# A change to a kernel

A Trainium2 kernel in Tile. Each change is traced through the code before it is run; then its result is given, and at the end why.

## The inputs

From the reference program:

~~~python
D_MODEL = 2048
BATCH = 1
SEQ = 256
DEPTH = 2
GRID_W = 64
CTX_LEN = 256
EPS = 1e-6
NA_HEADS = 16
NA_HEAD_DIM = 128
NA_WIDTH = NA_HEADS * NA_HEAD_DIM
NA_KH = 8
NA_KW = 16
SSD_HEAD_DIM = 64
SSD_WIDTH = D_MODEL
SSD_HEADS = SSD_WIDTH // SSD_HEAD_DIM
SSD_GROUPS = 8
SSD_HPG = SSD_HEADS // SSD_GROUPS
SSD_STATE = 128
SSD_CONV = 5
SSD_CHUNK = 128
SSD_XBC = SSD_WIDTH + 2 * SSD_GROUPS * SSD_STATE
SC_WIDTH = D_MODEL
SC_CONV = 3
MIX_WIDTH = NA_WIDTH + SSD_WIDTH
COL_Q = 0
COL_GATE_A = COL_Q + NA_WIDTH
COL_Z = COL_GATE_A + NA_WIDTH
COL_K = COL_Z + SSD_WIDTH
COL_V = COL_K + NA_WIDTH
COL_XBC = COL_V + NA_WIDTH
COL_DT = COL_XBC + SSD_XBC
EVEN_IN = COL_DT + 2 * SSD_HEADS
ODD_IN = 4 * SC_WIDTH
N_EVEN = (DEPTH + 1) // 2
N_ODD = DEPTH // 2
DEPTH_2 = 1
CHUNK = 64
Q_BLOCK = 128
HEAD_DIM = 128
D_MIX = D_MODEL
D_SB = D_MIX // 2
D_CH = D_MIX - D_SB
N_HEADS_SB = D_SB // HEAD_DIM
N_HEADS_CH = D_CH // HEAD_DIM
LEFT_CHUNKS = 8
BAND = LEFT_CHUNKS + 1
REL_CLIP = 256
def setup_inputs(seed=0):
    out = dict(first_inputs(seed))
    for name, value in second_inputs(seed + 1).items():
        if name != "x":
            out[name + "_2"] = value
    return out
def setup_inputs(seed=0):
    import zlib
    import numpy as np
    out = dict(_drawn_inputs(seed))
    spreads = {}
    factors = {'ctx': 2.874,
     'ssd_conv_b': 7.522,
     'ssd_d': 7.229,
     'ssd_norm_g': 4.451,
     'q_norm_g': 8.0,
     'k_norm_g': 8.0,
     'na_rpb': 8.0,
     'norm_g_2': 6.776,
     'q_norm_g_2': 8.0,
     'k_norm_g_2': 8.0,
     'rel_bias_2': 8.0}
    for name, (base, spread) in spreads.items():
        noise = np.random.default_rng([zlib.crc32(name.encode()), seed]).standard_normal(out[name].shape)
        drawn = base * np.exp(spread * noise) if base else spread * noise
        out[name] = jnp.asarray(drawn.astype(out[name].dtype))
    for name, factor in factors.items():
        out[name] = (out[name] * factor).astype(out[name].dtype)
    return out
~~~

## The kernel

This version passes the check below. Parts that the changes do not touch are left out, as marked.

~~~python
from collections import deque
from contextlib import ExitStack
from itertools import cycle
import concourse.bass as bass
import concourse.tile as tile
from concourse import mybir
from concourse._compat import with_exitstack
F32 = mybir.dt.float32
F32R = mybir.dt.float32r
ACTF = mybir.ActivationFunctionType
ALU = mybir.AluOpType
AXL = mybir.AxisListType
D = 2048
S = 256
KT = D // 128
EPS = 1e-6
NEG = -1e30
Q0, GA0, Z0, K0, V0, XBC0, DT0 = 0, 2048, 4096, 6144, 8192, 10240, 14336
@with_exitstack
def two_blocks(
    ctx: ExitStack,
    tc: tile.TileContext,
# ... lines 23 to 51 left out
):
    nc = tc.nc
    w_in = w_in[0]
    cst = ctx.enter_context(tc.tile_pool(name="cst", bufs=1))
    wk = ctx.enter_context(tc.tile_pool(name="wk", bufs=1))
    dram = ctx.enter_context(tc.tile_pool(name="dram", bufs=1, space=bass.MemoryType.DRAM))
    psp = ctx.enter_context(tc.tile_pool(name="psp", bufs=1, space=bass.MemoryType.PSUM))
    ACC, AUX = 5, 3
    def acc():
        return psp.tile([128, 512], F32, tag="acc", bufs=ACC, name="acc")
    def aux():
        return psp.tile([128, 512], F32, tag="aux", bufs=AUX, name="aux")
    TAGS = {"w8": (8, 2), "y8": (8, 4), "q4": (4, 1), "g4": (4, 1), "pa": (2, 2),
            "a2": (2, 2), "b2": (2, 2), "c2": (2, 2), "d2": (2, 2), "p2": (2, 2), "ac": (2, 1),
            "t1": (1, 2), "u1": (1, 2), "x1": (2, 2), "jk": (0.5, 1)}
    def work(shape, tag, dtype=F32):
        return wk.tile(shape, dtype, tag=tag, bufs=TAGS[tag][1], name=tag)
    def tap(name, ap):
        if taps is not None and name in taps:
            nc.sync.dma_start(out=taps[name], in_=ap)
    def act(out, in_, func=ACTF.Identity, **kw):
        nc.scalar.activation(out=out, in_=in_, func=func, **kw)
    def tt(out, a, b, op, eng=None):
        (eng or nc.vector).tensor_tensor(out=out, in0=a, in1=b, op=op)
    def ts(out, a, s1, op0, s2=None, op1=None):
        if op1 is None:
            nc.vector.tensor_scalar(out=out, in0=a, scalar1=s1, scalar2=None, op0=op0)
        else:
            nc.vector.tensor_scalar(out=out, in0=a, scalar1=s1, scalar2=s2, op0=op0, op1=op1)
    def stt(out, a, s, b, op0, op1):
        nc.vector.scalar_tensor_tensor(out=out, in0=a, scalar=s, in1=b, op0=op0, op1=op1)
    def flat(t):
        return t.rearrange("p a b -> p (a b)")
    def mm(o, lhsT, rhs, start=True, stop=True):
        nc.tensor.matmul(out=o, lhsT=lhsT, rhs=rhs, start=start, stop=stop, skip_group_check=True)
    def tr(o, src, idn=None):
        nc.tensor.transpose(out=o, in_=src, identity=ident if idn is None else idn)
    ADD, SUB, MUL, MAX = ALU.add, ALU.subtract, ALU.mult, ALU.max
    ident = cst.tile([128, 128], F32, name="ident")
    ones_r = cst.tile([128, 128], F32R, name="ones_r")
    ones = ones_r.bitcast(F32)
    mhalf = cst.tile([128, 16], F32, name="mhalf")
# ... lines 94 to 98 left out
    zer_one = cst.tile([128, 3], F32, name="zer_one")
    nc.gpsimd.memset(zer_one, 0.0)
    nc.gpsimd.memset(zer_one[:, 1:2], 1.0)
    def sel(name, keep, step, cm, op, fill, base=0):
        t = cst.tile([128, 128], F32, name=name)
        nc.gpsimd.memset(t, keep)
        nc.gpsimd.affine_select(out=t, in_=t, pattern=[[step, 128]], compare_op=op, fill=fill, base=base, channel_multiplier=cm)
        return t
    nc.gpsimd.affine_select(out=ident, in_=ident, pattern=[[-1, 128]], compare_op=ALU.not_equal, fill=1.0, base=0, channel_multiplier=1)
# ... lines 108 to 111 left out
    NR = 0
# ... lines 113 to 118 left out
        for i, nm in enumerate(names):
# ... lines 120 to 123 left out
    vecs = cst.tile([128, NR], F32, name="vecs")
    x8 = [work([128, D], "y8") for _ in range(4)]
    def vcol(name, k=0, n=1):
        b = col_of[name] + k
        return vecs[:, b:b + n]
    cond = cst.tile([128, KT, 2], F32, name="cond")
    row_t = {}
    def load_rows(i):
        beg, end = ends[i - 1] if i else 0, ends[i]
        rt = work([end - beg, 128], ("t1", "c2", "u1", "u1", "jk")[i])
        for r0, ap, n in rows:
            a, b = max(r0, beg), min(r0 + n, end)
            if a < b:
                load = (nc.scalar if i == 1 else nc.sync).dma_start(out=rt[a - beg:b - beg, :], in_=ap[a - r0:b - r0, :])
                if i > 1:
                    tc.keep_in_program_order(load)
        row_t[i] = rt
    def turn_rows(i):
        beg, end = ends[i - 1] if i else 0, ends[i]
        rt = row_t[i]
        ps = aux()
        tr(ps[:, 0:end - beg], rt, ident[0:end - beg, 0:end - beg])
        nc.vector.tensor_copy(out=vecs[:, beg:end], in_=ps[:, 0:end - beg])
    load_rows(0)
    turn_rows(0)
    th = work([128, 32], "t1")
    act(th, vcol("c", 0, 32), ACTF.Tanh, scale=0.5)
    stt(th, th, 1.0, vcol("c", 0, 32), ADD, MUL)
    ts(cond, th.rearrange("p (j k) -> p k j", j=2), 0.5, MUL)
    def rstd_of(dst, ss, n, inv):
        v = wk.tile([128, 16], F32, tag="rs", bufs=4, name="rsv")
        ts(v[:, 0:n], ss, inv, MUL, EPS, ADD)
        tt(dst, v[:, 0:n], mhalf[:, 0:n], ALU.pow, nc.gpsimd)
    def load_raw(W, kt0, n, col0, ncol):
        raw = wk.tile([128, n, ncol], F32, tag="raw", bufs=4, name="raw")
        nc.sync.dma_start(out=raw, in_=W[kt0 * 128:(kt0 + n) * 128, col0:col0 + ncol].rearrange("(k p) c -> p k c", p=128))
        return raw
    def split(raw, shape, tag, bufs):
        h = wk.tile(shape, F32R, tag=tag + "h", bufs=bufs, name=tag + "h")
        l = wk.tile(shape, F32R, tag=tag + "l", bufs=bufs, name=tag + "l")
        nc.scalar.copy(out=h, in_=raw)
        tt(l, raw, h.bitcast(F32), SUB)
        return h, l
    gqk = cst.tile([128, 1], F32, name="gqk")
    gqk2 = cst.tile([128, 1], F32, name="gqk2")
    load_rows(1)
    turn_rows(1)
    def later_rows():
        for i in range(2, len(ends)):
            turn_rows(i)
        stt(gqk, vcol("q_g"), 128.0 ** -0.5, vcol("k_g"), MUL, MUL)
        stt(gqk2, vcol("q_g2"), 128.0 ** -0.5, vcol("k_g2"), MUL, MUL)
        for nm, n in (("conv_w", 160), ("conv_b", 32)):
            ts(vcol(nm, 0, n), vcol(nm, 0, n), 0.5, MUL)
    def token_norms():
        for j in range(4):
            src = (x if j < 2 else con)[0]
            nc.sync.dma_start(out=x8[j], in_=src[(j % 2) * 128:(j % 2) * 128 + 128, :])
        ss0 = cst.tile([128, 4], F32, name="ss0")
        rs0 = cst.tile([128, 4], F32, name="rs0")
        junk = work([128, D], "w8")
        for j in range(4):
            act(junk, x8[j], ACTF.Square, accum_out=ss0[:, j:j + 1])
            rstd_of(rs0[:, j:j + 1], ss0[:, j:j + 1], 1, 1.0 / D)
            ts(x8[j], x8[j], rs0[:, j:j + 1], MUL)
    class Tile_:
        def __init__(self, W, kt0, n, col0, ncol, use, split_=True, before=None, after=None, steps=1):
            self.src, self.use_, self.split_ = (W, kt0, n, col0, ncol), use, split_
            self.before, self.after, self.steps = before, after, steps
        raw = None
        def load(self):
            if self.raw is None:
                self.raw = load_raw(*self.src)
        def prep(self):
            self.w = split(self.raw, list(self.raw.shape), "w", 3) if self.split_ else self.raw
        def use(self):
            self.use_(self.w)
            self.raw = self.w = None
    class Pair(Tile_):
        def __init__(self, tag, kt0, n, col0, use):
            super().__init__(ada_w[0], kt0, n, col0, 512 // n, use, split_=False)
            self.tag = tag
        def load(self):
            W, kt0, n, col0, ncol = self.src
            if TAGS.get(self.tag, (4, 1))[0] == 2:
                self.raw = [work([128, 512], self.tag) for _ in range(2)]
            else:
                t = wk.tile([128, 2, 512], F32, tag="raw", bufs=4, name="raw") if self.tag == "raw" else work([128, 2, 512], self.tag)
                self.raw = [t[:, 0], t[:, 1]]
            for i in range(2):
                if n == 4:
                    src = W[kt0 * 128:(kt0 + 4) * 128, i * D + col0:i * D + col0 + ncol].rearrange("(k p) c -> p k c", p=128)
                else:
                    src = W[(kt0 + i) * 128:(kt0 + i + 1) * 128, 0:2 * D].rearrange("p (w c) -> p w c", w=2)[:, :, col0:col0 + ncol]
                nc.sync.dma_start(out=self.raw[i].rearrange("p (a c) -> p a c", c=ncol), in_=src)
    class Stacked(Tile_):
        def prep(self):
            self.w = w = wk.tile(list(self.raw.shape), F32R, tag="wh", bufs=3, name="wh")
            nc.scalar.copy(out=w[:, :, 0:64], in_=self.raw[:, :, 64:128])
            tt(w[:, :, 64:128], self.raw[:, :, 64:128], w[:, :, 0:64].bitcast(F32), SUB)
    LOADS, SPLITS, ROWS_AT = 10, 2, 74
    ADA_RING = ("a2", "raw", "b2", "pa", "raw", "p2")
    PARTS = {"k": list(range(0, 17, 2)), "v": list(range(0, 17, 2)), "q": [0, 4, 16], "g": [0, 16]}
    SLABS = [(1, "", ()), (1, "", ())] + [(2, "kv", (2, 6))] * 7
    AFTER, READY = "qqkv", 2
    LAST1, LAST2 = (256, 256), (256, 256)
    X_AT = 2
    urgent, normal = deque(), deque()
    def step(q, n=1):
        while q and n:
            try:
                next(q[0])
                n -= 1
            except StopIteration:
                q.popleft()
    def drain(q):
        while q:
            step(q)
    def run(items):
        for i in range(-LOADS, len(items)):
            if i == X_AT - LOADS:
                token_norms()
                for it in ahead:
                    it.load()
            if i == ROWS_AT:
                for r in range(2, len(ends)):
                    load_rows(r)
            if i == ROWS_AT + 8:
                later_rows()
            if i + LOADS < len(items):
                items[i + LOADS].load()
            if 0 <= i + SPLITS < len(items):
                items[i + SPLITS].prep()
            if i < 0:
                continue
            it = items[i]
            if it.before:
                it.before()
            it.use()
            if it.after:
                it.after()
            step(urgent, 1)
            step(normal, it.steps)
    def product(kind, W, kts, col0, ncol, ps, A, k_first, k_last, before=None, after=None, steps=1, n=None):
        n = n or 1024 // ncol
        kts = list(kts)
        items = []
        def use_of(grp):
            def use(w):
                wh, wl = w
                for j, p in enumerate(ps()):
                    for q, k in enumerate(grp):
                        ah, al = A(k)
                        st, sp = k == k_first, k == k_last
                        if kind == "N":
                            o, t0 = p
                            sl = slice(t0, t0 + 128)
                            mm(o, ah[:, sl], wh[:, q], st, False)
                            mm(o, ah[:, sl], wl[:, q], False, False)
                            mm(o, al[:, sl], wh[:, q], False, sp)
                        else:
                            o, b0, t0, t1 = p
                            sl = slice(j * 128, j * 128 + 128)
                            mm(o, wh[:, q, sl], ah[:, t0:t1], st and b0, False)
                            mm(o, wh[:, q, sl], al[:, t0:t1], False, False)
                            mm(o, wl[:, q, sl], ah[:, t0:t1], False, sp)
            return use
        for i in range(0, len(kts), n):
            grp = kts[i:i + n]
            items.append(Tile_(W, grp[0], len(grp), col0, ncol, use_of(grp), steps=steps))
        items[0].before, items[-1].after = before, after
        return items
    def once(make):
        got = []
        def get():
            if not got:
                got.append(make())
            return got[0]
        return get
    def nps(toks, ncol=512):
        return once(lambda: [(acc()[:, 0:ncol], 128 * k) for k in toks])
    def tps(nb):
        def make():
            tl = [acc() for _ in range(nb // 2)]
            return [(tl[b // 2][:, (b % 2) * 256:(b % 2) * 256 + 256], b % 2 == 0, 0, 256) for b in range(nb)]
        return once(make)
    def bps(nb):
        return once(lambda: [(acc(), True, 0, 512) for _ in range(nb)])
    def banks(ps):
        return [bass.AP(p[0].tensor, p[0].offset, [list(p[0].ap[0]), [1, 512]]) for p in ps()[::2]]
    ada = {}
    for nm in ("sh0", "sc0"):
        ada[nm] = cst.tile([128, KT, 2], F32, name=nm)
    for nm in ("sh1", "sc1"):
        ada[nm] = cst.tile([128, KT], F32, name=nm)
    gates, held = {}, []
    A0 = cst.tile([128, KT, 2], F32, name="A0")
    cond4 = work([128, 4, 32], "ac")
    nc.gpsimd.memset(cond4, 0.0)
    nc.gpsimd.tensor_copy(out=cond4[:, :, 0:2], in_=cond[:, 0:4])
    sel4 = cst.tile([128, 2], F32, name="sel4")
    nc.gpsimd.memset(sel4, 0.0)
    for q in range(4):
        nc.gpsimd.affine_select(out=sel4, in_=sel4, pattern=[[-1, 2]], compare_op=ALU.not_equal, fill=1.0, base=-32 * q, channel_multiplier=1)
    hT = [None] * KT
    def A_h(k):
        return hT[k]
    def modulated(ps, scale_col, shift_col):
        n = len(scale_col)
        h = work([128, n * 256], "c2")
        for j in range(n):
            sl = slice(j * 256, j * 256 + 256)
            if shift_col is None:
                act(h[:, sl], ps[:, sl], scale=scale_col[j])
            else:
                act(h[:, sl], ps[:, sl], scale=scale_col[j], bias=shift_col[j])
        return split(h, [128, n * 256], "a", 16)
    ADA_TAGS = cycle(ADA_RING)
    def ada0_slab(s, nk):
        box = {}
        n = nk * 128
        def use_of(i):
            def use(raw):
                if i == 0:
                    box["ps"] = aux()
                    box["raw"] = []
                box["raw"] += raw
                if i % nk < nk - 1:
                    return
                k0 = i // nk * 4
                for q in range(4):
                    k = k0 + q
                    lhsT, m = (cond4[:, q], 32) if k0 == 0 else (cond[:, k], 2)
                    if nk == 1:
                        for w in range(2):
                            mm(box["ps"][q * 32:q * 32 + m, w * n:w * n + n], lhsT, box["raw"][w][:, q * n:q * n + n], k0 == 0 and w == 0, k0 == 12)
                    else:
                        mm(box["ps"][q * 32:q * 32 + m], lhsT, box["raw"][q], k0 == 0, k0 == 12)
                box["raw"] = []
                if k0 == 12:
                    urgent.append(finish())
            return use
        def finish():
            row = work([128, 2 * n], "d2")
            act(row, box["ps"][:, 0:2 * n], ACTF.Copy)
            yield
            ps = aux()
            for b in range(2 * nk):
                mm(ps[:, b * 2:b * 2 + 2], row[:, b * 128:b * 128 + 128], sel4)
            ks = slice(s, s + nk)
            two = lambda ap: ap.unsqueeze(2).to_broadcast([128, nk, 2])
            for w, nm in enumerate(("sh0", "sc0")):
                tt(ada[nm][:, ks], ps[:, w * nk * 2:(w + 1) * nk * 2].rearrange("p (k j) -> p k j", j=2), two(vcol("b_" + nm, s, nk)), ADD)
            stt(A0[:, ks], ada["sc0"][:, ks], 1.0, two(vcol("ng0", s, nk)), ADD, MUL)
            for k in range(s, s + nk):
                ps = aux()
                for j in range(4):
                    tr(ps[:, j * 128:j * 128 + 128], x8[j][:, k * 128:k * 128 + 128])
                hT[k] = modulated(ps, [A0[:, k, j:j + 1] for j in range(2)], [ada["sh0"][:, k, j:j + 1] for j in range(2)])
                yield
        return [Pair(next(ADA_TAGS), i * 4 // nk, 4 // nk, s * 128, use_of(i)) for i in range(4 * nk)]
    def ada_later(layer, part, nm):
        gate = part == 2
        def use_of(blk, q, box):
            def use(raw):
                if q == 0:
                    box["a"] = a = work([128, 512], "ac")
                    if gate:
                        nc.gpsimd.memset(a, 0.0)
                        nc.sync.dma_start(out=a[0:1], in_=ada_b[layer:layer + 1, 2 * D + blk * 512:2 * D + blk * 512 + 512])
                a = box["a"]
                for k2 in range(2):
                    k = q * 2 + k2
                    if k == 0 and not gate:
                        ts(a, raw[:, k2], cond[:, k, 0:1], MUL)
                    else:
                        stt(a, raw[:, k2], cond[:, k, 0:1], a, MUL, ADD)
                if q == 7:
                    (held if nm == "g0" and blk == 0 else urgent).append(close(blk, a))
            return use
        def close(blk, a):
            yield
            ps = aux()
            if gate:
                if nm not in gates:
                    gates[nm] = work([128, 4, 512], "w8")
                h, l = [work([128, 512], "a2", F32R) for _ in range(2)]
                nc.scalar.copy(out=h, in_=a)
                tt(l, a, h.bitcast(F32), SUB)
                yield
                mm(ps, ones_r, h, True, False)
                mm(ps, ones_r, l, False, True)
                act(gates[nm][:, blk], ps, ACTF.Copy)
            else:
                for b in range(4):
                    mm(ps[:, b:b + 1], a[:, b * 128:b * 128 + 128], ones[:, 0:1])
                tt(ada[nm][:, blk * 4:blk * 4 + 4], ps[:, 0:4], vcol("b_" + nm, blk * 4, 4), ADD)
            yield
        blocks = []
        for blk in range(4):
            box = {}
            blocks.append([Tile_(ada_w[layer], q * 2, 2, part * D + blk * 512, 512, use_of(blk, q, box), split_=False, steps=0) for q in range(8)])
        return blocks
    def mixed(items, more, every):
        out_ = []
        for i, it in enumerate(items):
            out_.append(it)
            if more and i % every == every - 1:
                out_.append(more.pop(0))
        return out_
    nwin = cst.tile([128, 64], F32, name="nwin")
    nc.gpsimd.memset(nwin, 0.0)
    for hf in range(2):
        m = nwin[64 * hf:64 * hf + 64]
        nc.gpsimd.affine_select(out=m[:, 0:48], in_=m[:, 0:48], pattern=[[1, 48]], compare_op=ALU.is_ge, fill=NEG, base=8 - 63, channel_multiplier=1)
        nc.gpsimd.affine_select(out=m[:, 16:64], in_=m[:, 16:64], pattern=[[-1, 48]], compare_op=ALU.is_ge, fill=NEG, base=7 - 16 + 63, channel_multiplier=-1)
    up_eq = sel("up_eq", 1.0, 1, -1, ALU.is_ge, 0.0)
    dn_eq = sel("dn_eq", 1.0, -1, 1, ALU.is_ge, 0.0)
    up_st = sel("up_st", 1.0, 1, -1, ALU.is_gt, 0.0)
    dn_st = sel("dn_st", 1.0, -1, 1, ALU.is_gt, 0.0)
    neg_dn = sel("neg_dn", 0.0, 1, -1, ALU.is_ge, NEG)
    neg_up = sel("neg_up", 0.0, -1, 1, ALU.is_ge, NEG)
    ntri = sel("ntri", -1.0, -1, 1, ALU.is_ge, 0.0)
    nones = cst.tile([128, 128], F32, name="nones")
    nc.gpsimd.memset(nones, -1.0)
    yT = []
    def y_tile(kt):
        while kt // 8 >= len(yT):
            yT.append(work([128, 8, 256], "y8"))
        return yT[kt // 8][:, kt % 8, :]
    def y_pairs(hs):
        def get(p):
            if p not in hs:
                t = yT[p // 4][:, (p % 4) * 2:(p % 4) * 2 + 2, :]
                hs[p] = split(flat(t), [128, 512], "a", 16)
            return hs[p]
        def A(k):
            return tuple(t[:, (k % 2) * 256:(k % 2) * 256 + 256] for t in get(k // 2))
        A.get = get
        return A
    def reversed_blocks(ap, n):
        return bass.AP(ap.tensor, ap.offset + n - 1, [list(ap.ap[0]), [n, 256 // n], [-1, n]])
    def softmax_rows(sc, nm):
        rsum = wk.tile([128, 1], F32, tag="rsum", bufs=4, name="rsum")
        act(sc, sc, ACTF.Exp, bias=nm, accum_out=rsum)
        rr = wk.tile([128, 1], F32, tag="rr", bufs=4, name="rr")
        nc.vector.reciprocal(out=rr, in_=rsum)
        ts(sc, sc, rr, MUL)
    def scored(parts):
        mx = -3.0e38
        for dst, ps, bias in parts:
            m = wk.tile([128, 1], F32, tag="mx", bufs=4, name="mx")
            nc.vector.tensor_tensor_reduce(out=dst, in0=ps, in1=bias, scale=1.0, scalar=mx, op0=ADD, op1=MAX, accum_out=m)
            mx = m
        nm = wk.tile([128, 1], F32, tag="nmx", bufs=4, name="nmx")
        ts(nm, mx, -1.0, MUL)
        return nm
    def head_normed(dst, ps, scale=1.0):
        ssq = wk.tile([128, 4], F32, tag="ssq", bufs=4, name="ssq")
        r4 = wk.tile([128, 4], F32, tag="r4", bufs=4, name="r4")
        if ps is not None:
            act(dst, ps, ACTF.Copy, scale=scale)
        for h in range(4):
            jk = work([128, 128], "jk")
            act(jk, dst[:, h * 128:h * 128 + 128], ACTF.Square, accum_out=ssq[:, h:h + 1])
        rstd_of(r4, ssq, 4, 1.0 / 128)
        d3 = dst.rearrange("p (h e) -> p h e", h=4)
        tt(d3, d3, r4.unsqueeze(2).to_broadcast([128, 4, 128]), MUL)
    def silu_T(dst, ps):
        act(dst, ps, ACTF.Tanh, scale=0.5)
        stt(dst, dst, 1.0, ps, ADD, MUL)
        ts(dst, dst, 0.5, MUL)
    def na_items(g):
        t = {}
        kp, vp, qp, gp = nps(range(4)), nps(range(4)), nps(range(2)), tps(4)
        def k_done():
            t["k"] = work([128, 4, 512], "w8")
            for j in range(4):
                head_normed(t["k"][:, j], kp()[j][0])
        def v_done():
            t["v"] = work([128, 4, 512], "y8")
            for j in range(4):
                act(t["v"][:, j], vp()[j][0], ACTF.Copy)
        def q_done():
            t["q"] = work([128, 2, 512], "q4")
            for j in range(2):
                head_normed(t["q"][:, j], qp()[j][0])
        def g_done():
            t["g"] = work([128, 4, 256], "g4")
            for b, bank in enumerate(banks(gp)):
                silu_T(flat(t["g"][:, 2 * b:2 * b + 2]), bank)
            na_heads(g, t)
# ... lines 516 to 519 left out
    def na_heads(g, t):
        for h4 in range(4):
            normal.append(na_head(g * 4 + h4, h4, t["k"], t["v"], t["q"], t["g"]))
    def na_parts():
        t = {}
        def k_done(bk):
            for i, bank in enumerate(bk):
                d = t["k"][:, i]
                if PARTS["k"] != [0, 16]:
                    tt(d, bank, d, ADD)
                else:
                    act(d, bank, ACTF.Copy)
                head_normed(d, None)
        def q_done(bk):
            for i, bank in enumerate(bk):
                d = t["q"][:, i]
                if len(PARTS["q"]) > 2:
                    tt(d, bank, d, ADD)
                else:
                    act(d, bank, ACTF.Copy)
                head_normed(d, None)
        def v_done(bk):
            part = t["v"]
            t["v"] = work([128, 4, 512], "y8")
            for i, bank in enumerate(bk):
                tt(t["v"][:, i], bank, part[:, i], ADD)
        def g_done(bk):
            for i, bank in enumerate(bk):
                d = flat(t["g"][:, 2 * i:2 * i + 2])
                if len(PARTS["g"]) > 2:
                    tt(bank, bank, d, ADD)
                silu_T(d, bank)
            na_heads(0, t)
# ... lines 553 to 569 left out
        for nm, kind, col0, make, shape, tag, done in (
                ("k", "N", K0, lambda: nps(range(4)), [128, 4, 512], "w8", k_done),
                ("q", "N", Q0, lambda: nps(range(2)), [128, 2, 512], "q4", q_done),
                ("v", "N", V0, lambda: nps(range(4)), [128, 4, 512], "w8", v_done),
                ("g", "T", GA0, lambda: tps(4), [128, 4, 256], "g4", g_done)):
# ... lines 575 to 606 left out
        def scores(t):
            ps = aux()
            tq = slice(t * 128, t * 128 + 128)
            mm(ps, qh[:, tq], kh, True, False)
            mm(ps, qh[:, tq], kl, False, False)
            mm(ps, ql[:, tq], kh, False, True)
            s = work([128, 512], "a2")
            o = 128 * (1 - t)
            nm = scored([(s[:, 0:256], ps[:, 0:256], b[:, o:o + 256]),
                         (s[:, 256:512], ps[:, 256:512], zer_one[:, 0:1].to_broadcast([128, 256]))])
            softmax_rows(s, nm)
            sc.append(s)
        def turned(t):
            ps = aux()
            for j in range(4):
                tr(ps[:, j * 128:j * 128 + 128], sc[t][:, j * 128:j * 128 + 128])
            p = work([128, 512], "p2")
            act(p, ps, ACTF.Copy)
            pT.append(p)
# ... lines 626 to 645 left out
            def use(w):
                if i == 0:
                    box["ps"] = acc()
                ps = box["ps"]
                for q in range(8):
                    k = i * 8 + q
                    ah, al = A_h(k)
                    mm(ps, w[:, q], ah, k == 0, False)
                    mm(ps[0:64], w[:, q, 0:64], al, False, k == 15)
                if i == 1:
                    normal.append(ssd_dt(ps))
            return use
        return [Stacked(w_in, i * 8, 8, DT0 - 64, 128, use_of(i)) for i in range(2)]
    def ssd_dt(pd):
# ... lines 660 to 667 left out
        na = cst.tile([128, 64], F32, name="na")
# ... lines 669 to 675 left out
        dt = cst.tile([128, 4, 64], F32, name="dt")
# ... lines 677 to 697 left out
        F, B = slice(0, 32), slice(32, 64)
        ncs = cst.tile([128, 2, 64], F32, name="ncs")
        ecs = cst.tile([128, 2, 64], F32, name="ecs")
        etot = cst.tile([128, 2, 64], F32, name="etot")
        te = cst.tile([128, 4, 64], F32, name="te")
        cs_d = dram.tile([2, 64, 128], F32, name="cs_d")
# ... lines 704 to 731 left out
        dsk = cst.tile([128, 32], F32, name="dsk")
        nc.scalar.dma_start(out=dsk, in_=ssd_d[0].partition_broadcast(128))
        sd.update(dt=dt, ncs=ncs, ecs=ecs, etot=etot, te=te, cs_d=cs_d, dsk=dsk)
        yield
    def conv_silu(dst, ps, blk, nseq):
        src = work([128, nseq, 256], "pa")
        act(src, ps.rearrange("p (s t) -> p s t", s=nseq), ACTF.Copy)
        u = work([128, nseq, 256], "a2")
        act(u, src, scale=vcol("conv_w", 64 + blk), bias=vcol("conv_b", blk))
        for k in (0, 1, 3, 4):
            o, i = max(0, 2 - k), max(0, k - 2)
            n = 256 - abs(k - 2)
            stt(u[:, :, o:o + n], src[:, :, i:i + n], vcol("conv_w", k * 32 + blk), u[:, :, o:o + n], MUL, ADD)
        act(dst, u, ACTF.Tanh)
        stt(dst, dst, 1.0, u, ADD, MUL)
    def tr4(dst, src):
        ps = aux()
        for j in range(4):
            tr(ps[:, j * 128:j * 128 + 128], src[:, j * 128:j * 128 + 128])
        act(dst, ps.rearrange("p (j q) -> p j q", j=4), ACTF.Copy)
    def conv_turned(ps, blk, tag, dst):
        t = work([128, 2, 256], tag)
        conv_silu(t, ps, blk, 2)
        return t, lambda: tr4(dst, flat(t))
    def ssd_items(sg_i):
        t = dict(BT=[], CT=[])
        xp, zp, cp, bp = bps(4), nps(range(2)), tps(2), bps(2)
        def x_chain():
            turns = []
            for b in range(4):
                turns.append(conv_turned(xp()[b][0], sg_i * 4 + b, "d2", t["xN"][:, :, b * 128:b * 128 + 128])[1])
                yield
                if b:
                    turns[b - 1]()
                yield
            yield
            turns[3]()
            yield
        def x_done():
            t["xN"] = work([128, 4, 512], "w8")
            urgent.append(x_chain())
        def z_done():
            t["sz"] = work([128, 2, 512], "g4")
            for j in range(2):
                silu_T(t["sz"][:, j], zp()[j][0])
        def c_chain():
            for b in range(2):
                cT = work([128, 1, 256], "t1")
                conv_silu(cT, cp()[b][0], 24 + sg_i * 2 + b, 1)
                t["CT"].append(cT)
            yield
# ... lines 783 to 796 left out
        def b_done():
            t["bN"] = work([128, 2, 4, 128], "q4")
            urgent.append(b_chain())
        return [product("T", w_in, range(16), XBC0 + sg_i * 512, 512, xp, A_h, 0, 15, after=x_done),
                product("N", w_in, range(16), Z0 + sg_i * 512, 512, zp, A_h, 0, 15, after=z_done),
                product("T", w_in, range(16), XBC0 + 3072 + sg_i * 256, 256, cp, A_h, 0, 15, after=lambda: urgent.append(c_chain())),
                product("T", w_in, range(16), XBC0 + 2048 + sg_i * 256, 256, bp, A_h, 0, 15, after=b_done)]
    def ssd_scan(sg_i, gi, BT, BN, CT, xN, sz):
# ... lines 805 to 809 left out
        def weighted(*jd):
            xw = work([128, 2, 256], "x1")
            for i, (j, d) in enumerate(jd):
                tt(r4(xw[:, i]), r4(xs[:, j]), bc(sd["te"][:, j, hd(d)]), MUL, nc.gpsimd)
            return xw
        def decays(q):
            E = []
# ... lines 817 to 820 left out
                for r in range(4):
                    o = d * 32 + g * 4 + r
                    act(e[:, r], e[:, r], ACTF.Exp, bias=sd["ncs"][:, q, o:o + 1])
                tt(e, e, bc(sd["dt"][:, q, hd(d)], 128), MUL)
                E.append(e)
            tt(E[0], E[0], E[1], ADD, nc.gpsimd)
            return E
        E = decays(0)
        st = [work([128, 2, 256], "p2") for _ in range(2)]
        xw = [weighted((2, d), (3, d)) for d in range(2)]
        yield
        ps = aux()
        for d in range(2):
            for j in range(2):
                mm(ps[:, d * 256:d * 256 + 256], BN[:, 2 + j], xw[d][:, j], j == 0, j == 1)
        act(flat(st[0]), ps, ACTF.Copy)
        xw = weighted((0, 0), (1, 1))
        yield
        ps = aux()
        for d in range(2):
            mm(ps[:, d * 256:d * 256 + 256], BN[:, d], xw[:, d])
            hn = st[1][:, d]
            tt(r4(hn), r4(st[0][:, d]), bc(sd["etot"][:, d, hd(d)]), MUL)
            tt(hn, hn, ps[:, d * 256:d * 256 + 256], ADD)
        for q in range(2):
            sl = slice(q * 128, q * 128 + 128)
            py = aux()
            mm(py[:, 0:128], flat(BT)[:, sl], flat(CT)[:, sl])
            w = E[0]
            tt(w, w, py[:, 0:128].unsqueeze(1).to_broadcast([128, 4, 128]), MUL)
            yield
            pi = aux()
            for d in range(2):
                mm(pi[:, d * 256:d * 256 + 256], flat(CT)[:, sl], st[0 if q == d else 1][:, d])
            it = flat(E[1]).rearrange("p (d r e) -> p d r e", d=2, r=4)
            ev = sd["ecs"][:, q].rearrange("p (d h) -> p d h", d=2)[:, :, g * 4:g * 4 + 4]
            tt(it, pi.rearrange("p (d r e) -> p d r e", d=2, r=4), ev.unsqueeze(3).to_broadcast([128, 2, 4, 64]), MUL)
            y = work([128, 256], "u1")
            tt(r4(y), r4(xs[:, q]), bc(sd["dsk"][:, g * 4:g * 4 + 4]), MUL, nc.gpsimd)
            tt(r4(y), r4(y), it[:, 0], ADD, nc.gpsimd)
            yield
            for r in range(4):
                mm(py[:, 256 + r * 64:320 + r * 64], w[:, r], xs[:, q, r * 64:r * 64 + 64])
            tt(y, y, py[:, 256:512], ADD)
            tt(r4(y), r4(y), it[:, 1], ADD)
            tap(f"y{g}_{q}", y)
            tt(y, y, sz[:, q, gi * 256:gi * 256 + 256], MUL)
            ssq = wk.tile([128, 1], F32, tag="ssg", bufs=4, name="ssg")
            rg = wk.tile([128, 1], F32, tag="rg", bufs=4, name="rg")
            act(it[:, 0].rearrange("p r e -> p (r e)"), y, ACTF.Square, accum_out=ssq)
            rstd_of(rg, ssq, 1, 1.0 / 256)
            ts(y, y, rg, MUL)
            if q == 0:
                E = decays(1)
            yield
            yield
            ps = aux()
            for b in range(2):
                tr(ps[:, b * 128:b * 128 + 128], y[:, b * 128:b * 128 + 128])
            for b in range(2):
                act(y_tile(16 + g * 2 + b)[:, sl], ps[:, b * 128:b * 128 + 128], ACTF.Copy, scale=vcol("ssd_g", g * 2 + b))
        yield
    def out_items(W, nkt, A, evac, parts, before_part=None, behind=None, last=(512,)):
        items = []
        allk = [k for p in parts for k in p]
        k0, k1 = allk[0], allk[-1]
        cols_ = [(0, 512), (512, 512), (1024, 512)]
        for n in last:
            cols_.append((sum(cols_[-1]), n))
        for groups in (cols_[:2], *([g] for g in cols_[2:])):
            ps = {g: nps(range(2), g[1]) for g in groups}
            for pi, part in enumerate(parts if len(groups) > 1 else [allk]):
                for g in groups:
                    new = product("N", W, part, *g, ps[g], A, k0, k1)
                    if g[0] == 0 and before_part and pi in before_part:
                        new[0].before = before_part[pi]
                    if pi == len(parts) - 1 or len(groups) == 1:
                        def done(g=g, ps=ps, i=cols_.index(g)):
                            for j in range(2):
                                evac(i, slice(g[0], sum(g)), j, ps[g]()[j][0])
                            if behind:
                                urgent.append(behind(*g))
                        new[-1].after = done
                    items += new
        return items
    def residual(gate, src, dst, ss):
        def evac(i, sl, j, ps):
            if gate is not None:
                t = work([128, sl.stop - sl.start], "c2")
                tt(t, ps, flat(gates[gate])[:, sl], MUL)
                ps = t
            d = dst(j, sl)
            tt(d, ps, src(j, sl), ADD)
            if ss is not None:
                act(t, d, ACTF.Square, accum_out=ss[:, j, i:i + 1])
            return d
        return evac
    def next_h(xs, ss, name, scale, shift):
        tot = cst.tile([128, 2], F32, name="tot" + name)
        r = cst.tile([128, 2], F32, name="r" + name)
        hs = []
        def prepare():
            nc.vector.reduce_sum(out=tot, in_=ss, axis=AXL.X)
            rstd_of(r, tot, 2, 1.0 / D)
            for b4 in range(4):
                xn = work([128, 2, 512], "w8")
                for j in range(2):
                    ts(xn[:, j], xs()[j][:, b4 * 512:b4 * 512 + 512], r[:, j:j + 1], MUL)
                for b2 in range(2):
                    ps = aux()
                    for b in range(2):
                        for j in range(2):
                            tr(ps[:, b * 256 + j * 128:b * 256 + j * 128 + 128], xn[:, j, (b2 * 2 + b) * 128:(b2 * 2 + b) * 128 + 128])
                    k = b4 * 4 + b2 * 2
                    hs.append(modulated(ps, [scale(k), scale(k + 1)], None if shift is None else [shift(k), shift(k + 1)]))
        return prepare, lambda k: tuple(t[:, (k % 2) * 256:(k % 2) * 256 + 256] for t in hs[k // 2])
    def scaled_h(xs, ss, name, scale):
        box, hs = {}, [None] * 8
        def columns(col0, ncol):
            yield
            for p in range(col0 // 256, (col0 + ncol) // 256):
                ps = aux()
                for b in range(2):
                    for j in range(2):
                        tr(ps[:, b * 256 + j * 128:b * 256 + j * 128 + 128], xs()[j][:, (2 * p + b) * 128:(2 * p + b) * 128 + 128])
                hs[p] = modulated(ps, [scale(2 * p), scale(2 * p + 1)], None)
                yield
        def factors():
            tot = cst.tile([128, 2], F32, name="tot" + name)
            box["r"] = r = cst.tile([128, 2], F32, name="r" + name)
            nc.vector.reduce_sum(out=tot, in_=ss, axis=AXL.X)
            rstd_of(r, tot, 2, 1.0 / D)
            yield
            rb = work([128, 2, 128], "t1")
            for j in range(2):
                ts(rb[:, j], ones, r[:, j:j + 1], MUL)
            yield
            ps = aux()
            for j in range(2):
                mm(ps[:, j * 128:j * 128 + 128], rb[:, j], ident)
            box["R"] = work([128, 256], "u1")
            act(box["R"], ps[:, 0:256], ACTF.Copy)
            yield
        return columns, factors, box, lambda k: tuple(t[:, (k % 2) * 256:(k % 2) * 256 + 256] for t in hs[k // 2])
    items = []
    first = na_parts()
    ahead = first["k"][:1]
    s = 0
    for nk, names, at in SLABS:
        sl_ = ada0_slab(s, nk)
        for i, (nm, p) in enumerate(zip(names, at)):
            sl_.insert(p + i, first[nm].pop(0))
        items += sl_
        s += nk
    assert s == 16
    for i, nm in enumerate(AFTER):
        it = first[nm].pop(0)
        if i == READY:
            it.before = lambda: drain(urgent)
        items.append(it)
    v1, g1 = first["q"], first["g"]
    more = sum(ada_later(1, 0, "sh1") + ada_later(1, 1, "sc1"), [])
    gate_blocks = ada_later(0, 2, "g0")
    more += gate_blocks.pop(0)
    EVERY = (1, 1, 2, 2)
    items += mixed(v1, more, 1) + mixed(g1, more, 2)
    items += dt_items()
    for g in range(1, 4):
        grp = na_items(g)
        for it, every in zip(grp, EVERY):
            items += mixed(it, more, every)
    assert not more
    for s_i in range(4):
        items += sum(ssd_items(s_i), [])
    x1 = []
    def x_src(j, sl):
        t = work([128, sl.stop - sl.start], "d2")
        nc.scalar.dma_start(out=t, in_=x[0][j * 128:j * 128 + 128, sl])
        return t
    def x1_dst(j, sl):
        if not x1:
            x1.extend(work([128, D], "y8") for _ in range(2))
        return x1[j][:, sl]
    ya, yb = list(range(16)), list(range(16, 32))
    ss1 = cst.tile([128, 2, 3 + len(LAST1)], F32, name="ss1")
    def all_first():
        drain(urgent)
        drain(normal)
        for i, y in enumerate(yT):
            tap(f"yT{i}", y)
    new = out_items(w_out[0], 32, y_pairs({}), residual("g0", x_src, x1_dst, ss1), [ya, yb], {1: all_first}, last=LAST1)
    new[1].before = lambda: urgent.extend(held)
    more = sum(gate_blocks, [])
    items += mixed(new, more, 2)
    assert not more
    A1 = cst.tile([128, KT], F32, name="A1")
    prep1, h1 = next_h(lambda: x1, ss1, "1", lambda k: A1[:, k:k + 1], lambda k: ada["sh1"][:, k:k + 1])
    def start_sc():
        for j in range(2):
            tap(f"x1_{j}", x1[j])
        stt(A1, ada["sc1"], 1.0, vcol("ng1", 0, 16), ADD, MUL)
        prep1()
        yT.clear()
        y_tile(15)
    more = sum(ada_later(1, 2, "g1"), [])
    for j in range(4):
        t = {}
        cgp, hvp, ggp, bgp = tps(4), tps(4), tps(4), tps(4)
        def cg_done(cgp=cgp, t=t):
            t["cg"] = [work([128, 2, 256], "b2") for _ in range(2)]
            for b, bank in enumerate(banks(cgp)):
                act(flat(t["cg"][b]), bank, ACTF.Copy)
        def hv_done(hvp=hvp, t=t, j=j):
            t["cv"] = work([128, 4, 256], "q4")
            for b, bank in enumerate(banks(hvp)):
                u = work([128, 2, 256], "pa")
                tt(u, bank.rearrange("p (s t) -> p s t", s=2), t["cg"][b], MUL)
                for e in range(2):
                    blk = j * 4 + b * 2 + e
                    o = t["cv"][:, b * 2 + e]
                    act(o, u[:, e], ACTF.Copy, scale=vcol("sc_cw", 16 + blk))
                    stt(o[:, 1:256], u[:, e, 0:255], vcol("sc_cw", blk), o[:, 1:256], MUL, ADD)
                    stt(o[:, 0:255], u[:, e, 1:256], vcol("sc_cw", 32 + blk), o[:, 0:255], MUL, ADD)
        def gg_done(ggp=ggp, t=t):
            t["g"] = work([128, 4, 256], "g4")
            for b, bank in enumerate(banks(ggp)):
                o = flat(t["g"][:, 2 * b:2 * b + 2])
                silu_T(o, bank)
                tt(o, o, flat(t["cv"][:, 2 * b:2 * b + 2]), MUL)
        def bg_done(bgp=bgp, t=t, j=j):
            for b, bank in enumerate(banks(bgp)):
                kt = j * 4 + b * 2
                dst = yT[kt // 8][:, kt % 8:kt % 8 + 2, :]
                tt(flat(dst), bank, flat(t["g"][:, 2 * b:2 * b + 2]), MUL)
        for off, p_, done in ((2048, cgp, cg_done), (4096, hvp, hv_done), (6144, ggp, gg_done), (0, bgp, bg_done)):
            new = product("T", sc_in[0], range(16), off + j * 512, 512, p_, h1, 0, 15, after=done)
            if j == 0 and off == 2048:
                new[0].before = start_sc
            items += mixed(new, more, 3)
    assert not more
    ss2 = cst.tile([128, 2, 4], F32, name="ss2")
    x1_at = lambda j, sl: x1[j][:, sl]
    columns2, factors2, norm2, h2 = scaled_h(lambda: x1, ss2, "2", lambda k: vcol("ng2", k))
    items += out_items(sc_out[0], 16, y_pairs({}), residual("g1", x1_at, x1_at, ss2), [list(range(12)), list(range(12, 16))], behind=columns2)
    sec = {}
    def start_second():
        for j in range(2):
            tap(f"x2_{j}", x1[j])
        urgent.append(factors2())
        yT.clear()
        y_tile(15)
        sec["cb"] = [work([128, 384], "pa") for i in range(2)]
        for t in sec["cb"]:
            nc.gpsimd.memset(t[64:128, 64:128], NEG)
            nc.gpsimd.memset(t[64:128, 320:384], NEG)
        sec["neg"] = m = work([128, 384], "ac")
        nc.gpsimd.memset(m, 0.0)
        for o in (0, 256):
            nc.gpsimd.affine_select(out=m[:, o:o + 128], in_=m[:, o:o + 128], pattern=[[1, 128]], compare_op=ALU.is_gt, fill=NEG, base=0, channel_multiplier=-1)
    def by_R(dst, bank, by=1.0):
        two = lambda ap: ap.rearrange("p (s t) -> p s t", s=2)
        stt(two(dst), two(bank), by, norm2["R"].unsqueeze(1).to_broadcast([128, 2, 256]), MUL, MUL)
    def ch_items(hf):
        base = 4096 + hf * 512
        t = {}
        qp, kp, vp, gp = nps(range(2)), nps(range(2)), nps(range(2)), tps(4)
        def q_done():
            t["qk"] = work([128, 2, 2, 512], "w8")
            for j in range(2):
                head_normed(t["qk"][:, 0, j], qp()[j][0], norm2["r"][:, j:j + 1])
        def k_done():
            for j in range(2):
                head_normed(t["qk"][:, 1, j], kp()[j][0], norm2["r"][:, j:j + 1])
        def v_done():
            t["v"] = work([128, 2, 512], "q4")
            for j in range(2):
                act(t["v"][:, j], vp()[j][0], ACTF.Copy, scale=norm2["r"][:, j:j + 1])
        def g_done():
            t["g"] = work([128, 4, 256], "g4")
            for b, bank in enumerate(banks(gp)):
                by_R(bank, bank)
                silu_T(flat(t["g"][:, 2 * b:2 * b + 2]), bank)
            for h4 in range(4):
                normal.append(ch_head(hf * 4 + h4, h4, t["qk"][:, 0], t["qk"][:, 1], t["v"], t["g"]))
# ... lines 1105 to 1108 left out
    def ch_head(h, h4, qn, kn, vn, sg):
        hs = slice(h4 * 128, h4 * 128 + 128)
        b = sec["cb"][h % 2]
        R = lambda off, n, w: bass.AP(rel_rev.tensor, h * 320 + off, [[1, n], [1, w]])
# ... lines 1113 to 1147 left out
        def qk_done(i, p_):
            def done():
                if i == 0:
                    t["qk"] = work([128, 2, 4, 256], "w8")
                for b, bank in enumerate(banks(p_)):
                    by_R(flat(t["qk"][:, i, 2 * b:2 * b + 2]), bank, 128.0 ** -0.5 if i == 0 else 1.0)
            return done
        def v_done():
            t["v"] = work([128, 2, 512], "q4")
            for j in range(2):
                act(t["v"][:, j], vp()[j][0], ACTF.Copy, scale=norm2["r"][:, j:j + 1])
        def g_done():
            t["g"] = work([128, 4, 256], "g4")
            for b, bank in enumerate(banks(gp)):
                by_R(bank, bank)
                silu_T(flat(t["g"][:, 2 * b:2 * b + 2]), bank)
            for h4 in range(4):
                normal.append(sb_head(hf * 4 + h4, h4, t["qk"][:, 0], t["qk"][:, 1], t["v"], t["g"]))
# ... lines 1166 to 1200 left out
    second[0].before = start_second
    items += second
    add2 = residual(None, x1_at, lambda j, sl: work([128, sl.stop - sl.start], "d2"), None)
    def last_evac(i, sl, j, ps):
        nc.sync.dma_start(out=out[0][j * 128:j * 128 + 128, sl], in_=add2(i, sl, j, ps))
    def all_second():
        drain(urgent)
        drain(normal)
    early = [0, 1, 2, 3, 8, 9, 10, 11, 12, 13, 14, 15]
    items += out_items(w_out2[0], 16, y_pairs({}), last_evac, [early, [4, 5, 6, 7]], {1: all_second}, last=LAST2)
    run(items)
_INS = [
    "x", "c", "ctx", "c_ctx", "ada_w", "ada_b", "norm_g", "na_ssd_w_in", "ssd_conv_w", "ssd_conv_b", "ssd_a_log",
# ... lines 1214 to 1216 left out
_OUTS = [((1, 256, 2048), "float32")]
def kernel(**inputs):
# ... lines 1219 to 1225 left out
    for name in _INS:
# ... lines 1227 to 1231 left out
        args.append(nc.dram_tensor(f"in_{name}_dram", a.shape, _mybir.dt.from_np(a.dtype), kind="ExternalInput").ap())
    for i, (shape, dtype) in enumerate(_OUTS):
        dt = _mybir.dt.from_np(_np.dtype(dtype))
        args.append(nc.dram_tensor(f"out_{i}_dram", shape, dt, kind="ExternalOutput").ap())
# ... lines 1236 to 1241 left out
~~~

## The check

Each version is built for the chip and then run in the instruction-level simulator with its race detector on. The run must end, and the outputs must be finite and agree with the reference within bounds. A version can fail by a data race, a semaphore race, a deadlock, NaN or inf, wrong values, a read of memory that it has not written, or a refusal by the build. The simulator fills memory that was never written with NaN and refuses most reads of bytes that still belong to an earlier tile. Tile gives a tile its slot at its first write; tiles of one tag take their slots in the order in which the code first writes them, while other ready work may be reordered; a deadlock over slots is found when the kernel is built.

## Change 1, to the kernel above

~~~diff
--- before.py
+++ after.py
@@ -1010,9 +1010,8 @@
             tap(f"yT{i}", y)
     new = out_items(w_out[0], 32, y_pairs({}), residual("g0", x_src, x1_dst, ss1), [ya, yb], {1: all_first}, last=LAST1)
     new[1].before = lambda: urgent.extend(held)
-    more = sum(gate_blocks, [])
-    items += mixed(new, more, 2)
-    assert not more
+    items += mixed(new[:28], gate_blocks[0], 3) + mixed(new[28:44], gate_blocks[1], 2) + mixed(new[44:], gate_blocks[2], 2)
+    assert not sum(gate_blocks, [])
     A1 = cst.tile([128, KT], F32, name="A1")
     prep1, h1 = next_h(lambda: x1, ss1, "1", lambda k: A1[:, k:k + 1], lambda k: ada["sh1"][:, k:k + 1])
     def start_sc():
~~~

### Trace

1. The single hunk replaces `more = sum(gate_blocks, [])` and `mixed(new, more, 2)` with three calls: `new[:28]` with `gate_blocks[0]` every 3, `new[28:44]` with `gate_blocks[1]` every 2, and `new[44:]` with `gate_blocks[2]` every 2. The assert becomes `assert not sum(gate_blocks, [])`. Only item order changes. The buffers affected are tags `raw` (loads), `ac` (the accumulator `a`), `a2` (h, l), `aux` PSUM, and `gates["g0"]`, a `[128, 4, 512]` tile in tag `w8`.

2. Length of `new`. With `LAST1 = (256, 256)` the column groups are (0,512), (512,512), (1024,512), (1536,256), (1792,256). `n = 1024 // ncol` gives 2 k-tiles per item at 512 columns and 4 at 256. The first two groups interleave over `ya` and `yb`: new[0:8] group 0, new[8:16] group 1, new[16:24] group 0, new[24:32] group 1. Group (1024,512) takes 16 items, new[32:48]. Group (1536,256) takes 8 items, new[48:56], and (1792,256) takes new[56:64]. The total is 64, and the slices cover all of it.

3. Does every gate item get placed? `gate_blocks.pop(0)` removed block 0 earlier, so indices 0, 1, 2 are blocks 1, 2, 3, each of 8 items. Slice one has insertion points i = 2, 5, ..., 26, which is 9 points. Slice two has 1, 3, ..., 15, which is 8. Slice three has 1, 3, ..., 19, which is 10. `more.pop(0)` empties each list in place, so the assert holds.

4. Accumulator slot `ac` has one buffer. Block 1's q = 0 now follows new[2] and its q = 7 follows new[23]. Block 2 runs from after new[29] to after new[43], and block 3 starts after new[45]. If `urgent` holds nothing else, block 2's `close` takes its first step in its own q = 7 item, splits `a` at new[44], and multiplies at new[45]. Its reads of `a` are thus issued before block 3's q = 0 asks for the slot. This spacing closes.

5. Is each gate block written before its reader? The reader is `tt(t, ps, flat(gates[gate])[:, sl], MUL)`, run from the `after` of a group's last item. The writer is `act(gates[nm][:, blk], ps, ACTF.Copy)` in `close`, appended only `if q == 7`.
   - Group 0 reads columns 0:512 after new[23]. Block 0 is held until `new[1].before`, and `all_first` drains `urgent` before new[16], so it is written.
   - Group 1 reads 512:1024 after new[31]. Block 1's q = 7 follows new[23], and three `urgent` steps finish by new[25]. This closes.
   - Group (1024,512) reads 1024:1536 after new[47]. Block 2 is written at new[45]. This closes with two items to spare.

6. The fourth block by hand: slice three starts at new[44], so q0 follows new[45], q1 new[47], q2 new[49], q3 new[51], q4 new[53], q5 new[55], q6 new[57], q7 new[59]. Group (1536,256) ends at new[55], and its `done` runs `evac(i, slice(1536, 1792), j, ...)` in that item's `after`. At that moment only q0 to q4 have run. `close(3, a)` has not even been appended, so nothing has written `gates["g0"][:, 3]`. In the code before the change, block 3 followed new[33] to new[47], so its q7 came eight items before new[55].

7. Could a dependency or a drain rescue that read? Dependencies follow the order in which the code issues accesses. A read issued before its write has no producer to wait for, and the later `act` is instead ordered after the read. `run` calls `it.after()` directly, without draining `urgent`, and a drain would find no close for block 3 anyway.

8. What lies in those bytes? The gates tile came from `work([128, 4, 512], "w8")`, with two slots. Its first write is block 0's columns, and columns 1536:2048 of each partition are filled only by block 3. The `w8` slots were used earlier by `junk`, `t["k"]` and `t["xN"]`, each 8 KiB per partition, so the unwritten quarter still holds an earlier tile's bytes. The simulator refuses such a read, before any comparison of values.

9. Group (1792,256) ends at new[63]. Block 3's `close` starts in its own q7 item after new[59] and finishes by new[61] if nothing is ahead, so only the (1536,256) group is hit. The Trainium skill does not say anything that bears on this order; it is settled by the program.

10. Weighing: placement, the assert, the `ac` slot and the first three gate blocks close. The read of gate columns 1536:1792 at new[55] precedes their only write on every schedule. The forecast is a refused read of bytes this tile never wrote, with NaN or wrong values only as later consequences.

Verdict before the run: it reads memory that it has not written, or goes out of bounds (chance of passing: 3 in 100).

### Result

The version read memory that it had not written, or went out of bounds.

~~~text
RuntimeError: Attempt to read data for sbuf tensor w8_10553 (id: 1735) accessed memory that's potentially conflicting with
  - w8_8759 (line 68, id: 1477)
~~~

## Trying a fix

Steps 6 and 8 found it. The refused read of `w8_10553` (id 1735), over bytes of `w8_8759` (line 68, id 1477), fits `gates["g0"]` columns 1536:1792. Block 3 must close before new[55]; spacing 1 in the third slice keeps its place after block 2.

~~~diff
--- before.py
+++ after.py
@@ -1011,5 +1011,5 @@
     new = out_items(w_out[0], 32, y_pairs({}), residual("g0", x_src, x1_dst, ss1), [ya, yb], {1: all_first}, last=LAST1)
     new[1].before = lambda: urgent.extend(held)
-    items += mixed(new[:28], gate_blocks[0], 3) + mixed(new[28:44], gate_blocks[1], 2) + mixed(new[44:], gate_blocks[2], 2)
+    items += mixed(new[:28], gate_blocks[0], 3) + mixed(new[28:44], gate_blocks[1], 2) + mixed(new[44:], gate_blocks[2], 1)
     assert not sum(gate_blocks, [])
     A1 = cst.tile([128, KT], F32, name="A1")
~~~

Block 3 now follows new[44] to new[51]. Its close starts in the q7 item, splits at new[52] and writes at new[53], before the read at new[55]. Block 2 splits `a` at new[44], before block 3 takes the one `ac` slot. Denser use of the four `raw` slots is the new risk, though `mixed(v1, more, 1)` already has that density. A pass is likely. Chance of passing: 92 in 100.

The patched version passed the check.

The run confirms that spacing 1 in the third slice clears the refused read; the patched version was not run on a chip. The patch cures the fault, as block 3's gate write is now issued at new[53]. It gives up the wider spacing of block 3 but keeps its later start, after new[44] and not new[33]. Moving the slice bounds earlier, together with a tighter spacing in the first slice, is another place to mend.

## Why change 1 failed

The rule is that a read issued before its write has no producer to wait for, since Tile takes dependencies in the order in which the code issues the accesses. The program sets that order here: the `after` of the (1536,256) group's last item calls `evac` directly, and `close` is queued only `if q == 7`. Before the change block 3 followed new[33] to new[47], so its write was issued by new[49].

A chip would be harmed: it would multiply by stale bytes as gates (not run).

The trace in hindsight. Step 6 decided it. Recounted, the 64 items, the 9, 8 and 10 insertion points and the old new[33] to new[47] all hold. Step 8 foresaw the refusal over an earlier `w8` tile, and step 7 rightly found no rescue in dependencies or a drain. Steps 4 and 5 recount correctly. The patched version passed with the first two slices as the change had them, which agrees with both.

To carry over. When items that produce a tile piece by piece are re-spaced among their consumers, find for each piece the item that issues its last write, including the extra generator steps after its last load. Check that this comes before the `after` of the group that reads the piece, which runs ahead of that item's own step.
